# A change to a kernel

A Trainium2 kernel in Tile. Each change is traced through the code before it is run; then its result is given, and at the end why.

## The inputs

From the reference program:

~~~python
D_MODEL = 1024
BATCH = 1
SEQ = 2048
DEPTH = 1
GRID_W = 64
N_HEADS = 8
N_KV_HEADS = 2
HEAD_DIM = 64
GQA_GROUP = N_HEADS // N_KV_HEADS
ATTN_WIDTH = N_HEADS * HEAD_DIM
KV_WIDTH = N_KV_HEADS * HEAD_DIM
LRU_WIDTH = D_MODEL - ATTN_WIDTH
LRU_BLOCKS = 8
LRU_BLOCK = LRU_WIDTH // LRU_BLOCKS
LRU_C = 8.0
LRU_CONV_W = 4
D_FF = 3 * D_MODEL
FFN_CONV_W = 3
Q_BLOCK = 128
ROPE_THETA = 10000.0
EPS = 1e-6
IN_WIDTH = ATTN_WIDTH + 2 * KV_WIDTH + 2 * LRU_WIDTH
kernel_name = "hymba_attn_rglru_convffn_encoder"
_drawn_inputs = setup_inputs
def setup_inputs(seed: int = 0) -> dict:
    key = jax.random.key(seed)
    ks = jax.random.split(key, 32)
    f32 = jnp.float32
    def nrm(k, shape, scale):
        return jax.random.normal(k, shape, f32) * scale
    def gain(k, shape):
        return 1.0 + 0.02 * jax.random.normal(k, shape, f32)
    def lam_init(k):
        u = jax.random.uniform(k, (DEPTH, LRU_WIDTH), f32, 0.9, 0.999)
        a = u ** (1.0 / LRU_C)
        return jnp.log(a) - jnp.log1p(-a)
    L = DEPTH
    return {
        "x": jax.random.normal(ks[0], (BATCH, SEQ, D_MODEL), f32),
        "norm1_g": gain(ks[1], (L, D_MODEL)),
        "w_in": nrm(ks[2], (L, D_MODEL, IN_WIDTH), D_MODEL ** -0.5),
        "q_norm_g": gain(ks[3], (L, HEAD_DIM)),
        "k_norm_g": gain(ks[4], (L, HEAD_DIM)),
        "lru_conv_w": nrm(ks[5], (L, LRU_CONV_W, LRU_WIDTH), LRU_CONV_W ** -0.5),
        "lru_conv_b": nrm(ks[6], (L, LRU_WIDTH), 0.01),
        "wa_f": nrm(ks[7], (L, LRU_BLOCKS, LRU_BLOCK, LRU_BLOCK), LRU_BLOCK ** -0.5),
        "ba_f": nrm(ks[8], (L, LRU_BLOCKS, LRU_BLOCK), 0.01),
        "wx_f": nrm(ks[9], (L, LRU_BLOCKS, LRU_BLOCK, LRU_BLOCK), LRU_BLOCK ** -0.5),
        "bx_f": nrm(ks[10], (L, LRU_BLOCKS, LRU_BLOCK), 0.01),
        "lam_f": lam_init(ks[11]),
        "wa_b": nrm(ks[12], (L, LRU_BLOCKS, LRU_BLOCK, LRU_BLOCK), LRU_BLOCK ** -0.5),
        "ba_b": nrm(ks[13], (L, LRU_BLOCKS, LRU_BLOCK), 0.01),
        "wx_b": nrm(ks[14], (L, LRU_BLOCKS, LRU_BLOCK, LRU_BLOCK), LRU_BLOCK ** -0.5),
        "bx_b": nrm(ks[15], (L, LRU_BLOCKS, LRU_BLOCK), 0.01),
        "lam_b": lam_init(ks[16]),
        "w_out": nrm(ks[17], (L, D_MODEL, D_MODEL), D_MODEL ** -0.5),
        "norm2_g": gain(ks[18], (L, D_MODEL)),
        "w_up": nrm(ks[19], (L, D_MODEL, 2 * D_FF), D_MODEL ** -0.5),
        "up_conv_w": nrm(ks[20], (L, FFN_CONV_W, 2 * D_FF), FFN_CONV_W ** -0.5),
        "up_conv_b": nrm(ks[21], (L, 2 * D_FF), 0.01),
        "w_down": nrm(ks[22], (L, D_FF, D_MODEL), D_FF ** -0.5),
        "final_g": gain(ks[23], (D_MODEL,)),
    }
def setup_inputs(seed=0):
    import zlib
    import numpy as np
    out = dict(_drawn_inputs(seed))
    spreads = {}
    factors = {'norm1_g': 4.126,
     'q_norm_g': 8.0,
     'k_norm_g': 8.0,
     'ba_f': 43.027,
     'bx_f': 40.27,
     'ba_b': 47.772,
     'bx_b': 43.629,
     'norm2_g': 11.763,
     'up_conv_b': 22.38,
     'final_g': 8.447}
    for name, (base, spread) in spreads.items():
        noise = np.random.default_rng([zlib.crc32(name.encode()), seed]).standard_normal(out[name].shape)
        drawn = base * np.exp(spread * noise) if base else spread * noise
        out[name] = __import__('jax').numpy.asarray(drawn.astype(out[name].dtype))
    for name, factor in factors.items():
        out[name] = (out[name] * factor).astype(out[name].dtype)
    return out
~~~

## The kernel

This version passes the check below. Parts that the changes do not touch are left out, as marked.

~~~python
import math
from contextlib import ExitStack
import numpy as np
import concourse.bass as bass
import concourse.tile as tile
from concourse import mybir
from concourse._compat import with_exitstack
F32 = mybir.dt.float32
F32R = mybir.dt.float32r
BF16 = mybir.dt.bfloat16
I32 = mybir.dt.int32
AF = mybir.ActivationFunctionType
ALU = mybir.AluOpType
AX = mybir.AxisListType
PSUM = bass.MemoryType.PSUM
DRAM = bass.MemoryType.DRAM
S = 2048
D = 1024
KT = 8
NB = 4
H = 8
KV = 2
HD = 64
# ... lines 24 to 27 left out
NU = NB * H
def f32(ap):
    return ap.bitcast(F32)
def raw_bits(ap):
    return f32(ap) if ap.dtype == F32R else ap
def advance(g, n):
    for _ in range(n):
        next(g, None)
def tail_part(g, n):
    for _ in range(n):
        next(g, None)
        yield
def chain(*gens):
    for g in gens:
        yield from g
def run_all(*streams):
    live = [[g, 0, n] for g, n in streams if g is not None]
    while live:
        live.sort(key=lambda s: (s[1] + 1) / s[2])
        s = live[0]
        try:
            next(s[0])
            s[1] += 1
        except StopIteration:
            live.remove(s)
def weave(main, n, *sides):
    done = [0] * len(sides)
    for i in range(n):
        next(main, None)
        for j, (g, c, a, z) in enumerate(sides):
            due = min(c, max(0, -(-c * (i + 1 - a) // (z - a))))
            advance(g, due - done[j])
            done[j] = max(due, done[j])
    for _ in main:
        pass
@with_exitstack
def block_kernel(ctx, tc, x, g1, wqkv, wxy, qkg, rope, cw, cb, wg, bg, lam, w_out, g2,
                 w_up, ucw, ucb, w_down, gf, ident, out):
    nc = tc.nc
    ACT, DVE, POOL, PE, SP = nc.scalar, nc.vector, nc.gpsimd, nc.tensor, nc.sync
    def dma(out, in_, eng=SP):
        eng.dma_start(out=raw_bits(out), in_=raw_bits(in_))
    const = ctx.enter_context(tc.tile_pool(name="const", bufs=1))
    dram = ctx.enter_context(tc.tile_pool(name="dram", bufs=1, space=DRAM))
    def load_const(name, shape, src):
# ... lines 73 to 82 stand in the diff
    sig_d = dram.tile([NB * 4, 2, 512], F32, name="sig_d")
    rin_d = dram.tile([NB * 4, 2, 512], F32, name="rin_d")
    last_d = dram.tile([2, 192, 512], F32, name="last_d")
    mx_d = [dram.tile([1, 512], F32R, name=f"mx_d{i}") for i in range(2)]
    x1_d = [dram.tile([4, 128, D], F32, name=f"x1_d{c}") for c in range(NB)]
    h2_d = [dram.tile([128, 2, D], F32R, name=f"h2_d{k}") for k in range(KT)]
    def rsqrt(pool, ss, n, scale, tag):
        v = pool.tile([128, n], F32, tag=f"{tag}v", name=f"{tag}v")
        y = pool.tile([128, n], F32, tag=f"{tag}y", name=f"{tag}y")
        t = pool.tile([128, n], F32, tag=f"{tag}t", name=f"{tag}t")
        DVE.tensor_scalar(v, ss, scale, EPS, ALU.mult, ALU.add)
        DVE.tensor_scalar(t.bitcast(I32), v.bitcast(I32), 1, None, ALU.arith_shift_right)
        DVE.tensor_scalar(y.bitcast(I32), t.bitcast(I32), -1, 0x5F3759DF, ALU.mult, ALU.add)
        for _ in range(3):
            DVE.tensor_tensor(out=t, in0=y, in1=y, op=ALU.mult)
            DVE.scalar_tensor_tensor(out=t, in0=t, scalar=-0.5, in1=v, op0=ALU.mult, op1=ALU.mult)
            DVE.scalar_tensor_tensor(out=y, in0=t, scalar=1.5, in1=y, op0=ALU.add, op1=ALU.mult)
        return y
    def split(hi, lo, src, e_hi, e_lo):
        if e_hi is ACT:
            ACT.activation(out=hi, in_=src, func=AF.Copy)
        elif e_hi is POOL:
            POOL.tensor_scalar(hi, src, 1.0, 1.0, ALU.mult, ALU.mult)
        else:
            DVE.tensor_copy(hi, src)
        e_lo.tensor_tensor(out=lo, in0=src, in1=f32(hi), op=ALU.subtract)
    def transposed_split(ps_pool, src, g, dst, e_hi):
        for k in range(KT):
            tp = ps_pool.tile([128, 512], F32, tag="tp", name="tp")
            for r in range(4):
                PE.transpose(tp[:, r * 128:(r + 1) * 128], src[r][:, k * 128:(k + 1) * 128], idn)
            hi, lo, done = dst(k)
            if e_hi is ACT:
                ACT.activation(out=hi, in_=tp, func=AF.Copy, scale=g[:, k:k + 1])
            else:
                DVE.tensor_scalar(hi, tp, g[:, k:k + 1], None, ALU.mult)
            DVE.scalar_tensor_tensor(out=lo, in0=tp, scalar=g[:, k:k + 1], in1=f32(hi), op0=ALU.mult, op1=ALU.subtract)
# ... lines 120 to 122 left out
    with tc.manual_schedule():
# ... lines 124 to 128 left out
        def opener(stack, side="left"):
            def pool(name, bufs, **kw):
                return stack.enter_context(tc.tile_pool(name=name, bufs=bufs, side=side, **kw))
            return pool
        ph1 = ExitStack()
        pool = opener(ph1)
        hp = pool("hp", 9)
        xp = pool("xp", 4)
        ps_t = pool("ps_t", 2, space=PSUM)
        ps_m = pool("ps_m", 4, space=PSUM)
        phr = ExitStack()
        pool = opener(phr, "right")
        ps_g = pool("ps_g", 2, space=PSUM)
# ... lines 142 to 146 left out
        phy = ExitStack()
        wyp = opener(phy, "right")("b_wy", 1)
        xt, hT = {}, {}
        def load_x(b):
            xt[b] = []
            for r in range(4):
                t = xp.tile([128, D], F32, tag="x", name="x_t")
                dma(out=t, in_=x[(b * 4 + r) * 128:(b * 4 + r + 1) * 128, :])
                xt[b].append(t)
        def prep(b, first, eng):
            for r0 in (0, 2):
                if first:
                    ss = t2p.tile([128, 2], F32, tag="ss", name="ss")
                    for r in (r0, r0 + 1):
                        junk = t2p.tile([128, D], BF16, tag="gy", name="junk")
                        ACT.activation(out=junk, in_=xt[b][r], func=AF.Square, accum_out=ss[:, r - r0:r - r0 + 1])
                        yield
                    y = rsqrt(t2p, ss, 2, 1.0 / D, "r2")
                    DVE.tensor_copy(rstd1[:, b * 4 + r0:b * 4 + r0 + 2], y)
                for r in (r0, r0 + 1):
                    y = rstd1[:, b * 4 + r:b * 4 + r + 1]
                    if eng is ACT:
                        ACT.activation(out=xt[b][r], in_=xt[b][r], func=AF.Copy, scale=y)
                    else:
                        eng.tensor_scalar(xt[b][r], xt[b][r], y, 1.0, ALU.mult, ALU.mult)
                    yield
# ... lines 173 to 179 stand in the diff
                return hi, lo, None
            yield from transposed_split(ps_t, xt.pop(b), g1_s, dst, e_hi)
            if after is not None:
                load_x(after)
        def products(n, mm, done, tg=None, ahead=2):
            if tg is None:
                for i in range(n):
                    for k in range(KT):
# ... lines 188 to 193 left out
            if ahead == 2:
                advance(tg, 2)
# ... lines 196 to 209 left out
            for _ in tg:
# ... lines 211 to 224 left out
        def decay():
# ... lines 226 to 232 left out
            DVE.tensor_scalar(z, y, 2.0, None, ALU.add)
# ... lines 234 to 236 left out
            DVE.tensor_scalar(y, q, 1.0 / 17, 1.0 / 15, ALU.mult, ALU.add)
            for c in (13, 11, 9, 7, 5, 3, 1):
                DVE.tensor_tensor(out=y, in0=y, in1=q, op=ALU.mult)
                DVE.tensor_scalar(y, y, 1.0 / c, None, ALU.add)
            DVE.tensor_tensor(out=y, in0=y, in1=z, op=ALU.mult)
            DVE.tensor_scalar(a1, lam_s, -1.0, 0.0, ALU.mult, ALU.max)
            DVE.scalar_tensor_tensor(out=y, in0=y, scalar=2.0, in1=a1, op0=ALU.mult, op1=ALU.add)
# ... lines 244 to 246 left out
        def lru(s, e, b):
# ... lines 248 to 250 left out
            for c0 in range(0, CT, 2):
                rt, it, us = {}, {}, {}
                both = [(ct, dr) for ct in (c0, c0 + 1) for dr in range(2)]
                def conv(ct):
                    xc = xcs[ct] = t1.tile([128, 512], F32, tag=f"xc{ct}", name="xc")
                    src = lambda j: xr[b, ct][:, o + j - 2:o + j - 2 + n]
                    POOL.tensor_scalar(xc[:, 0:n], src(0), cw_s[:, ct, 0:1], cb_s[:, ct:ct + 1], ALU.mult, ALU.add)
                    for j in range(1, 4):
                        DVE.scalar_tensor_tensor(out=xc[:, 0:n], in0=src(j), scalar=cw_s[:, ct, j:j + 1],
                                                 in1=xc[:, 0:n], op0=ALU.mult, op1=ALU.add)
                def gate(ct, g):
                    ps = ps_g.tile([128, 512], F32, tag="pg", name="pg")
                    PE.matmul(ps[:, 0:n], lhsT=wg_s[:, g, ct, :], rhs=xcs[ct][:, 0:n], start=True, stop=True)
# ... lines 264 to 274 left out
                def powers(ct, dr):
                    r, u, w = rt[ct, dr], us[ct, dr], dr * CT + ct
                    ACT.activation(out=r[:, 0:n], in_=r[:, 0:n], func=AF.Exp, scale=w8n[:, w:w + 1])
                    sq = t2p.tile([128, 512], F32, tag="sq", name="sq")
                    DVE.tensor_tensor(out=sq[:, 0:n], in0=r[:, 0:n], in1=r[:, 0:n], op=ALU.mult)
                    DVE.scalar_tensor_tensor(out=u[:, 0:n], in0=sq[:, 0:n], scalar=1.0, in1=u[:, 0:n],
                                             op0=ALU.add, op1=ALU.mult)
                def store(ct, dr):
# ... lines 283 to 288 left out
                    if dr == 0:
                        hf = t2p.tile([128, 512], F32, tag="hf", name="hf")
                        DVE.tensor_tensor_scan(out=hf[:, 0:n], data0=rt[ct, 0][:, 0:n], data1=i[:, 0:n],
                                               initial=0.0 if s == 0 else st[:, ct:ct + 1],
                                               op0=ALU.mult, op1=ALU.add)
# ... lines 294 to 305 left out
                for n_, q in enumerate(both):
# ... lines 307 to 327 left out
        phx = ExitStack()
        pool = opener(phx)
        wxp = pool("b_wx", 1)
        hpx = [pool("b_hx", 2)]
        gyp = pool("b_gy", 4)
        wx = {}
        def load_w(ct, e_hi=POOL, e_lo=POOL):
# ... lines 335 to 339 left out
            split(hi, lo, raw, e_hi, e_lo)
            wx[ct] = hi, lo
        def project(b, ct0):
            ps = {}
            def mm(i, k):
                if i not in ps:
                    ps[i] = ps_m.tile([128, 512], F32, tag="pm", name="pm")
                w_hi, w_lo = wx[ct0 + i]
                hi, lo = hT[b][k]
                for n, (lh, rh) in enumerate(((w_hi, hi), (w_hi, lo), (w_lo, hi))):
                    PE.matmul(ps[i], lhsT=lh[:, k, :], rhs=rh, start=k == 0 and n == 0, stop=k == KT - 1 and n == 2)
            return ps, mm
        def emit_xr(b, tg, ahead=2):
            ps, mm = project(b, 0)
            def done(ct):
# ... lines 355 to 360 left out
                if b == NB - 1:
# ... lines 362 to 364 left out
        def emit_yr(b):
# ... lines 366 to 370 left out
            def done(ct):
                if b < NB - 1:
# ... lines 373 to 387 left out
        run_all((prep(0, True, DVE), 8))
        load_w(2, ACT, DVE)
        load_w(3, ACT, DVE)
        dma(out=wg_s, in_=wg)
# ... lines 392 to 394 left out
        run_all((emit_xr(0, trans(0, 1, ACT)), 16))
        raws = []
        more = iter([(slice(k, k + 2), slice(0, 512)) for k in range(0, KT, 2)]
                    + [(slice(k, k + 4), slice(512, 768)) for k in range(0, KT, 4)])
        def load_raw():
            cut = next(more, None)
            if cut:
                w = cut[1].stop - cut[1].start
                raws.append(rawp.tile([128, 1024 // w, w], F32, tag="raw", name="raw"))
                dma(out=raws[-1], in_=wqkv[:, cut[0], cut[1]])
        for b in range(NB - 1):
            if b == NB - 2:
# ... lines 407 to 409 left out
            tg = trans(b + 1, (2, 3, 2)[b], ACT)
            weave(emit_yr(b), 16, (prep(b + 1, True, POOL), 9, 0, 8), (side, 17, 0, 16), (tg, 3, 9, 15))
            weave(emit_xr(b + 1, tg, 3), 16, (side, 18, 0, 16))
        phx.close()
        wqp = opener(phx)("a_wq", 1)
        wq_hi = wqp.tile([128, KT, 512], F32R, name="wq_hi")
        wq_lo = wqp.tile([128, KT, 512], F32R, name="wq_lo")
        def split_wq():
            for k in range(0, KT, 2):
                split(wq_hi[:, k:k + 2, :], wq_lo[:, k:k + 2, :], raws.pop(0), ACT, DVE)
                load_raw()
                yield
        tail = lru_of(NB - 1)
        weave(emit_yr(NB - 1), 16, (tail, 34, 0, 16), (prep(2, False, POOL), 4, 4, 16), (split_wq(), 4, 1, 13))
        phy.close()
        phk = ExitStack()
        with ExitStack() as ph:
            pool = opener(ph)
            wp = pool("a_w", 1)
# ... lines 429 to 436 stand in the diff
            wk_lo = wp.tile([128, KT, 256], F32R, name="wk_lo")
            def split_wk():
                for k in range(0, KT, 4):
                    split(wk_hi[:, k:k + 4, :], wk_lo[:, k:k + 4, :], raws.pop(0), ACT, DVE)
                    yield
                DVE.tensor_scalar(qkg_s[:, 0, :], qkg_s[:, 0, :], HD ** -0.5, None, ALU.mult)
            def tables(b):
                cs = s1.tile([128, 2, 4, HD], F32, tag="cs", name="cs")
                dma(out=cs, in_=rope[:, :, b * 4:b * 4 + 4, :])
                tab = s1.tile([128, 2, 2, 4, HD], F32, tag="tab", name="tab")
                for i in range(2):
                    gcos = qkg_s[:, i:i + 1, :].to_broadcast([128, 4, HD])
                    POOL.tensor_tensor(out=tab[:, i, 0], in0=cs[:, 0], in1=gcos, op=ALU.mult)
                    for o in range(2):
                        gs = qkg_s[:, i:i + 1, 32 * (1 - o):32 * (1 - o) + 32].to_broadcast([128, 4, 32])
# ... lines 452 to 467 stand in the diff
                ssk = sp_.tile([128, 8], F32, tag="ssk", name="ssk")
                vhl = s1.tile([128, 4, KV, 128], F32R, tag="vhl", name="vhl")
                ps = {}
                def mm(r, k):
                    if r not in ps:
                        ps[r] = (ps_k or ps_m).tile([128, 512], F32, tag="pm", name="zk")[:, 0:256]
                    hi, lo = hT[b][k]
                    for n, (lh, rh) in enumerate(((hi, wk_hi), (hi, wk_lo), (lo, wk_hi))):
                        PE.matmul(ps[r], lhsT=lh[:, r * 128:(r + 1) * 128], rhs=rh[:, k, :],
                                  start=k == 0 and n == 0, stop=k == KT - 1 and n == 2)
                def done(r):
                    sq = sp_.tile([128, 512], F32, tag="sq", name="sq")
                    ACT.activation(out=sq[:, 0:128], in_=ps[r][:, 0:128], func=AF.Square)
                    ACT.activation(out=zk_t[b][:, r, :], in_=ps[r][:, 0:128], func=AF.Copy)
                    vps = ps[r][:, 128:256].rearrange("p (g d) -> p g d", d=HD)
                    ACT.activation(out=vhl[:, r, :, 64:128], in_=vps, func=AF.Copy)
                    DVE.tensor_reduce(out=ssk[:, r * 2:r * 2 + 2],
                                      in_=sq[:, 0:128].rearrange("p (h d) -> p h d", d=HD), axis=AX.X, op=ALU.add)
                    DVE.tensor_tensor(out=vhl[:, r, :, 0:64], in0=vps, in1=f32(vhl[:, r, :, 64:128]), op=ALU.subtract)
                    if r == 3:
# ... lines 488 to 502 stand in the diff
                                  op=ALU.mult)
                t2 = sp_.tile([128, 4, KV, HD], F32, tag="sq", name="t2")
                z4 = zk_t[b].rearrange("p r (h d) -> p r h d", d=HD)
                for o in range(2):
                    sin = tab[:, 1, 1, :, 32 * o:32 * o + 32].rearrange("p r (u d) -> p r u d", u=1)
                    DVE.tensor_tensor(out=t2[:, :, :, 32 * o:32 * o + 32], in0=z4[:, :, :, 32 * (1 - o):32 * (1 - o) + 32],
                                      in1=sin.to_broadcast([128, 4, KV, 32]), op=ALU.mult)
                cos = tab[:, 1, 0].rearrange("p r (u d) -> p r u d", u=1)
                DVE.tensor_tensor(out=z4, in0=z4, in1=cos.to_broadcast([128, 4, KV, HD]), op=ALU.mult)
# ... lines 512 to 518 stand in the diff
                zq_t[b] = []
                ps = {}
                def mm(r, k):
                    if r not in ps:
                        ps[r] = ps_m.tile([128, 512], F32, tag="pm", name="zq")
                    hi, lo = hT[b][k]
                    for n, (lh, rh) in enumerate(((hi, wq_hi), (hi, wq_lo), (lo, wq_hi))):
                        PE.matmul(ps[r], lhsT=lh[:, r * 128:(r + 1) * 128], rhs=rh[:, k, :],
                                  start=k == 0 and n == 0, stop=k == KT - 1 and n == 2)
                def done(r):
                    sq = sp_.tile([128, 512], F32, tag="sq", name="sq")
                    ACT.activation(out=sq, in_=ps[r], func=AF.Square)
                    z = zps[1 - b % 2].tile([128, 512], F32, tag="zq", name="zq_s")
                    ACT.activation(out=z, in_=ps[r], func=AF.Copy)
                    DVE.tensor_reduce(out=ssq[:, r * 8:r * 8 + 8], in_=sq.rearrange("p (h d) -> p h d", d=HD),
                                      axis=AX.X, op=ALU.add)
                    zq_t[b].append(z)
                    if r % 2:
# ... lines 537 to 551 stand in the diff
                    yield
            tabs = {}
# ... lines 554 to 562 stand in the diff
            weave(kv_proj(3), 16)
            tabs[3] = tables(3)
# ... lines 565 to 594 stand in the diff
        ph1.close()
        phw = ExitStack()
        pool = opener(phw)
        wop = pool("d_w", 1)
        lp = pool("d_l", 2)
        mlps = {1: pool("d_ml", 1)}
        mps = {1: pool("d_m", 1)}
        wo_hi = wop.tile([128, KT, D], F32R, name="wo_hi")
        wo_lo = wop.tile([128, KT, D], F32R, name="wo_lo")
        stb = wop.tile([128, CT], F32, name="stb")
        def split_wo():
            for k in range(KT):
# ... lines 607 to 611 left out
                for j in range(4):
                    cols = slice(j * 256, j * 256 + 256)
                    POOL.tensor_tensor(out=wo_lo[:, k, cols], in0=raw[:, cols], in1=f32(wo_hi[:, k, cols]),
# ... lines 615 to 618 left out
        def mix_parts(v):
            cols = slice(v * 256, (v + 1) * 256)
            def load(ct):
                t = lp.tile([128, 4, 256], F32, tag="l", name="l")
                dma(out=t, in_=lru_d[ct][:, :, cols])
                return t
            def parts(pool, src, t):
                hi = pool.tile([128, 256], F32R, tag=f"mh{t}", name="mh")
                lo = pool.tile([128, 256], F32R, tag=f"ml{t}", name="ml")
                split(hi, lo, src, ACT, DVE)
                return hi, lo
            ld = [load(0), load(1)]
            c, half = divmod(v, 2)
# ... lines 632 to 636 left out
            def lru_part(ct):
                a, bq, hf, gy = (ld[ct][:, i, :] for i in range(4))
                hb = lp.tile([128, 256], F32, tag="hb", name="hb")
                DVE.tensor_tensor_scan(out=hb[:, ::-1], data0=a[:, ::-1], data1=bq[:, ::-1],
                                       initial=0.0 if v == 2 * NB - 1 else stb[:, ct:ct + 1],
                                       op0=ALU.mult, op1=ALU.add)
                DVE.tensor_copy(stb[:, ct:ct + 1], hb[:, 0:1])
                DVE.tensor_tensor(out=hf, in0=hf, in1=hb, op=ALU.add)
                DVE.tensor_tensor(out=hf, in0=hf, in1=gy, op=ALU.mult)
                mix[v, 4 + ct] = parts(mlps[v % 2], hf, ct)
            for ct in (0, 1):
                lru_part(ct)
                ld.append(load(ct + 2))
# ... lines 650 to 656 left out
                yield
            for p in range(4):
                mix[v, p] = parts(mps[v % 2], o4[:, p, :], p)
                yield
            if early:
                lru_part(2)
                yield
                lru_part(3)
# ... lines 665 to 730 stand in the diff
                if u >= NU:
                    return
                g = group(u)
                ps = ps_s.tile([128, 2, 512], F32, tag="s", name="s")
                for h in range(2):
                    keys = slice((2 * i + h) * 128, (2 * i + h + 1) * 128)
                    PE.matmul(ps[:, h], lhsT=ka[g][:, keys], rhs=qa[u], start=True, stop=False)
                    PE.matmul(ps[:, h], lhsT=kb[g][:, keys], rhs=qb[u], start=False, stop=True)
                sps[m] = ps
            def prob(m):
                if m >= 8 * NU:
                    return
                ps = sps.pop(m)
# ... lines 744 to 748 left out
            def prob_lo(m):
                p, p_hi = pfs.pop(m)
# ... lines 751 to 753 left out
            def pv_hi(m):
                u, i = divmod(m, 8)
                p_hi = probs[m][0]
                if i == 0:
                    pa[u] = ps_ab.tile([128, 512], F32, tag="a", name="a")
                    acc[u] = ap_.tile([128, 512], F32, tag="acc", name="acc")
                for h in range(2):
                    kt = 2 * i + h
                    PE.matmul(pa[u], lhsT=vt[:, kt, group(u), 0:128], rhs=p_hi[:, h], start=kt == 0, stop=kt == 15)
                for h in range(2):
                    kt = 2 * i + h
                    if kt in (5, 9, 13, 15):
                        PE.matmul(pb[u], lhsT=ones_r[:, 0:65], rhs=p_hi[:, h], start=False, stop=False)
                    elif kt == 0:
                        POOL.tensor_scalar(acc[u], f32(p_hi[:, h]), 1.0, 1.0, ALU.mult, ALU.mult)
                    else:
                        POOL.tensor_tensor(out=acc[u], in0=acc[u], in1=f32(p_hi[:, h]), op=ALU.add)
            def pv_lo(m):
                u, i = divmod(m, 8)
                p_lo = probs.pop(m)[1]
                if i == 0:
                    pb[u] = ps_ab.tile([65, 512], F32, tag="b", name="b")
                for h in range(2):
                    kt = 2 * i + h
                    PE.matmul(pb[u], lhsT=vt[:, kt, group(u), 64:129], rhs=p_lo[:, h], start=kt == 0, stop=False)
                if i == 7:
                    PE.matmul(pb[u], lhsT=ones, rhs=acc.pop(u), start=False, stop=True)
            def finish(u):
                c, j = order[u]
                p, half = divmod(j, 2)
# ... lines 784 to 787 left out
                ACT.activation(out=e, in_=pa.pop(u), func=AF.Copy)
                yield
                ACT.activation(out=z[0:65], in_=pb.pop(u), func=AF.Copy)
                yield
                dma(out=sig_d[w, half:half + 1, :], in_=z[64:65])
                if u >= NU - 2:
# ... lines 794 to 801 left out
                e0, y, z0 = parts.pop((c, p))
# ... lines 803 to 807 left out
                POOL.tensor_tensor(out=e0, in0=e0, in1=y, op=ALU.add)
# ... lines 809 to 811 left out
                POOL.tensor_tensor(out=e0, in0=e0, in1=z0, op=ALU.add)
# ... lines 813 to 816 left out
                yield
                rr = fp.tile([128, 512], F32, tag="rr", name="rr")
                for half in range(2):
                    dma(out=rr[half * 64:half * 64 + 64], in_=rin_d[w, half:half + 1, :].to_broadcast([64, 512]))
                yield
                yield
                POOL.tensor_tensor(out=e0, in0=e0, in1=rr, op=ALU.mult)
# ... lines 824 to 837 stand in the diff
                for m in range(8 * NU):
                    u, i = divmod(m, 8)
                    if i == 0:
                        load_q(u + 2)
                    if u and i == 0:
                        pv_hi(m - 1)
                        ends = ends[-1:] + [finish(u - 1)]
                    if u and i == 1:
                        pv_lo(m - 2)
                    if i == 4:
                        max_store(u + 1)
                    if i == 5:
                        max_row(u + 1)
# ... lines 851 to 853 left out
                    max_step(m + AHEAD)
# ... lines 855 to 861 left out
                m = 8 * NU
# ... lines 863 to 867 left out
                yield from finish(NU - 1)
            att = attention()
            advance(att, 40)
            run_all((split_wo(), 48), (tail_part(att, 204), 204))
            run_all((att, 18), (mix_parts(2 * NB - 1), 16))
        phk.close()
        phh = ExitStack()
        h2p = opener(phh, "right")("h2", 1)
        phb, phe = ExitStack(), ExitStack()
        pool = opener(phb)
        rpool = opener(phe, "right")
        xp = rpool("d_x", 5)
        ops_.append(pool("d_o", 1))
        mlps[0] = pool("d_ml0", 1)
        mps[0] = pool("d_m0", 1)
        hs = rpool("d_hs", 4)
        sp_ = rpool("d_s", 2)
        ps_t = rpool("d_pt", 4, space=PSUM)
        ps_m = pool("d_pm", 4, space=PSUM)
        h2 = {1: [h2p.tile([128, 2, HALO], F32R, tag=f"h{k}", name="h2") for k in range(KT)]}
        NV = 2 * NB
# ... lines 889 to 893 left out
        def emit_out(v):
            ss = sp_.tile([128, 2], F32, tag="ss", name="ss")
            x1t[v] = []
            for r in range(2):
                n0 = 2 * v + 1 - r
                rows = slice((1 - r) * 128, (2 - r) * 128)
                ps = [ps_m.tile([128, 512], F32, tag="po", name="po") for _ in range(2)]
                x1 = xt.pop(n0)
                for i in range(2):
                    n = 0
                    for k in (4, 5, 6, 7, 0, 1, 2, 3):
                        hi, lo = mix[v, k]
                        for lh, rh in ((hi, wo_hi), (hi, wo_lo), (lo, wo_hi)):
                            PE.matmul(ps[i], lhsT=lh[:, rows], rhs=rh[:, k, i * 512:(i + 1) * 512],
# ... lines 908 to 911 left out
                    cols = slice(i * 512, i * 512 + 512)
                    DVE.tensor_tensor(out=x1[:, cols], in0=ps[i], in1=x1[:, cols], op=ALU.add)
                junk = sp_.tile([128, D], BF16, tag="junk", name="junk")
                ACT.activation(out=junk, in_=x1, func=AF.Square, accum_out=ss[:, r:r + 1])
                dma(out=x1_d[n0 // 4][n0 % 4], in_=x1, eng=ACT)
                x1t[v].append(x1)
                yield
            y = rsqrt(sp_, ss, 2, 1.0 / D, "r2")
            for r in range(2):
                ACT.activation(out=x1t[v][r], in_=x1t[v][r], func=AF.Copy, scale=y[:, r:r + 1])
        def finish_last():
            w = 3
            a, y, b, rr = (hs.tile([128, 512], F32, tag="st", name="fl") for _ in range(4))
            sc = sp_.tile([128, 8], F32, tag="sc", name="sc")
            dma(out=sc, in_=sig_d[w].rearrange("h (p q) -> (h p) q", q=8))
            for half in range(2):
                rows = slice(half * 64, half * 64 + 64)
                for i, t in enumerate((a, y, b)):
# ... lines 930 to 932 left out
            POOL.tensor_tensor(out=a, in0=a, in1=y, op=ALU.add)
            POOL.tensor_tensor(out=a, in0=a, in1=b, op=ALU.add)
# ... lines 935 to 937 left out
            for half in range(2):
                dma(out=rr[half * 64:half * 64 + 64], in_=rin_d[w, half:half + 1, :].to_broadcast([64, 512]))
# ... lines 940 to 943 left out
        def emit_h2(v):
            src = x1t.pop(v)
            for k0 in range(0, KT, 2):
                tp = ps_t.tile([128, 2, 256], F32, tag="tp", name="tp")
                for j in range(2):
                    for r in range(2):
                        PE.transpose(tp[:, j, (1 - r) * 128:(2 - r) * 128],
                                     src[r][:, (k0 + j) * 128:(k0 + j + 1) * 128], idn)
                for j in range(2):
# ... lines 953 to 959 left out
                    ACT.activation(out=hi, in_=tp[:, j], func=AF.Copy, scale=g2_s[:, k:k + 1])
# ... lines 961 to 1015 left out
        with ExitStack() as ph:
# ... lines 1017 to 1071 left out
            def down(i, r):
# ... lines 1073 to 1077 left out
                for j in range(2):
                    cols = slice(j * 512, (j + 1) * 512)
# ... lines 1080 to 1224 left out
def _tables():
# ... lines 1226 to 1229 left out
    cos, sin = np.cos(ang), np.sin(ang)
    tab = np.stack([np.concatenate([cos, cos], 1), np.concatenate([-sin, sin], 1)])
    return np.ascontiguousarray(tab.reshape(2, 16, 128, HD).transpose(2, 0, 1, 3)).astype(np.float32)
def kernel(**inputs):
# ... lines 1234 to 1275 left out
    for name, v in arrays.items():
        v = np.ascontiguousarray(v)
        feed[f"in_{name}"] = v
        args.append(nc.dram_tensor(f"in_{name}", v.shape, mybir.dt.from_np(v.dtype), kind="ExternalInput").ap())
    args.append(nc.dram_tensor("out_0", (S, D), F32, kind="ExternalOutput").ap())
# ... lines 1281 to 1284 left out
~~~

## The check

Each version is built for the chip and then run in the instruction-level simulator with its race detector on. The run must end, and the outputs must be finite and agree with the reference within bounds. A version can fail by a data race, a semaphore race, a deadlock, NaN or inf, wrong values, a read of memory that it has not written, or a refusal by the build. The simulator fills memory that was never written with NaN and refuses most reads of bytes that still belong to an earlier tile. Tile gives a tile its slot at its first write; tiles of one tag take their slots in the order in which the code first writes them, while other ready work may be reordered; a deadlock over slots is found when the kernel is built.

## Change 1, to the kernel above

~~~diff
--- before.py
+++ after.py
@@ -73,10 +73,8 @@
         t = const.tile(shape, F32, name=name)
         dma(out=t, in_=src)
         return t
-    qhi_d = [dram.tile([H * HD, 512], F32R, name=f"qhi_d{c}") for c in range(NB)]
-    qlo_d = [dram.tile([H * HD, 512], F32R, name=f"qlo_d{c}") for c in range(NB)]
-    khi_d = [dram.tile([128, 512], F32R, name=f"khi_d{c}") for c in range(NB)]
-    klo_d = [dram.tile([128, 512], F32R, name=f"klo_d{c}") for c in range(NB)]
+    q_d = [dram.tile([2, H * HD, 512], F32R, name=f"q_d{c}") for c in range(NB)]
+    k_d = [dram.tile([2, 128, 512], F32R, name=f"k_d{c}") for c in range(NB)]
     v_d = [dram.tile([128, 4, KV, 128], F32R, name=f"v_d{c}") for c in range(NB)]
     lru_d = [dram.tile([128, 4, S], F32, name=f"lru_d{ct}") for ct in range(CT)]
     o_d = [dram.tile([4, 128, 512], F32, name=f"o_d{c}") for c in range(NB)]
@@ -173,7 +171,7 @@
         def trans(b, after, e_hi):
             hT[b] = []
             def dst(k):
-                p = hpx[-1] if b % 2 == 0 and k < 2 else hp
+                p = hpx[-1] if b % 2 == 0 and k < (2 if len(hpx) < 2 else 1) else hp
                 hi = p.tile([128, 512], F32R, tag="hi", name="h_hi")
                 lo = p.tile([128, 512], F32R, tag="lo", name="h_lo")
                 hT[b].append((hi, lo))
@@ -429,8 +427,7 @@
             s1 = pool("a_s1", 1)
             sp_ = pool("a_s", 2)
             zps = [pool("a_z", 4)]
-            phz = ExitStack()
-            phh = ExitStack()
+            phz, phh = ExitStack(), ExitStack()
             qkg_s = wp.tile([128, 2, HD], F32, name="qkg_s")
             dma(out=qkg_s, in_=qkg)
             wk_hi = wp.tile([128, KT, 256], F32R, name="wk_hi")
@@ -452,16 +449,6 @@
                         POOL.tensor_tensor(out=tab[:, i, 1, :, 32 * o:32 * o + 32],
                                            in0=cs[:, 1, :, 32 * o:32 * o + 32], in1=gs, op=ALU.mult)
                 return tab
-            def rope_rows(z, y, tab, i, nh):
-                DVE.tensor_tensor(out=z, in0=z, in1=y.to_broadcast([128, nh, HD]), op=ALU.mult)
-                t2 = sp_.tile([128, nh, HD], F32, tag="sq", name="t2")
-                zs = z.rearrange("p h (o d) -> p h o d", o=2)[:, :, ::-1, :]
-                sin = tab[1].rearrange("p (u o d) -> p u o d", u=1, o=2)
-                cos = tab[0].rearrange("p (u d) -> p u d", u=1)
-                POOL.tensor_tensor(out=t2.rearrange("p h (o d) -> p h o d", o=2), in0=zs,
-                                   in1=sin.to_broadcast([128, nh, 2, 32]), op=ALU.mult)
-                DVE.tensor_tensor(out=z, in0=z, in1=cos.to_broadcast([128, nh, HD]), op=ALU.mult)
-                DVE.tensor_tensor(out=z, in0=z, in1=t2, op=ALU.add)
             zq_t, zk_t = {}, {}
             def kv_proj(b, tg=None):
                 zk_t[b] = s1.tile([128, 4, 128], F32, tag="zk", name="zk_s")
@@ -488,15 +475,13 @@
                         dma(out=v_d[b], in_=vhl)
                         zk_t[b, "y"] = rsqrt(sp_, ssk, 8, 1.0 / HD, "r8")
                 yield from products(4, mm, done, tg)
-            def to_dram(zs, hi_d, lo_d):
+            def to_dram(zs, d):
                 tp = ps_t.tile([128, 512], F32, tag="tp", name="tz")
                 for r in range(4):
                     PE.transpose(tp[:, r * 128:(r + 1) * 128], zs[r], idn)
-                th = sp_.tile([128, 512], F32R, tag="th", name="th")
-                tl = sp_.tile([128, 512], F32R, tag="tl", name="tl")
-                split(th, tl, tp, ACT, DVE)
-                dma(out=hi_d, in_=th)
-                dma(out=lo_d, in_=tl)
+                t = sp_.tile([128, 2, 512], F32R, tag="t", name="t")
+                split(t[:, 0], t[:, 1], tp, ACT, DVE)
+                dma(out=d.rearrange("e p q -> p e q"), in_=t)
             def k_rope(b, tab):
                 z = zk_t[b].rearrange("p r (h d) -> p (r h) d", d=HD)
                 DVE.tensor_tensor(out=z, in0=z, in1=zk_t[b, "y"].rearrange("p (h o) -> p h o", o=1).to_broadcast([128, 8, HD]),
@@ -512,7 +497,7 @@
                 DVE.tensor_tensor(out=z4, in0=z4, in1=t2, op=ALU.add)
                 yield
             def k_out(b):
-                to_dram([zk_t[b][:, r, :] for r in range(4)], khi_d[b], klo_d[b])
+                to_dram([zk_t[b][:, r, :] for r in range(4)], k_d[b])
                 yield
             def q_proj(b, tg=None):
                 ssq = sp_.tile([128, 32], F32, tag="ssq", name="ssq")
@@ -537,15 +522,26 @@
                         zq_t[b, r // 2] = rsqrt(sp_, ssq[:, r * 8 - 8:r * 8 + 8], 16, 1.0 / HD, "r16")
                 yield from products(4, mm, done, tg)
             def q_post(b, tab):
-                for r in range(4):
-                    y = zq_t[b, r // 2].rearrange("p (r h o) -> p r h o", r=2, o=1)
-                    z = zq_t[b][r].rearrange("p (h d) -> p h d", d=HD)
-                    rope_rows(z, y[:, r % 2], (tab[:, 0, 0, r, :], tab[:, 0, 1, r, :]), 0, 8)
+                for r0 in (0, 2):
+                    y = zq_t[b, r0 // 2].rearrange("p (r h o) -> p r h o", r=2, o=1)
+                    zs = [zq_t[b][r].rearrange("p (h d) -> p h d", d=HD) for r in (r0, r0 + 1)]
+                    t2 = [sp_.tile([128, 8, HD], F32, tag="sq", name="t2") for _ in range(2)]
+                    for i, z in enumerate(zs):
+                        DVE.tensor_tensor(out=z, in0=z, in1=y[:, i].to_broadcast([128, 8, HD]), op=ALU.mult)
+                        sin = tab[:, 0, 1, r0 + i, :].rearrange("p (u o d) -> p u o d", u=1, o=2)
+                        POOL.tensor_tensor(out=t2[i].rearrange("p h (o d) -> p h o d", o=2),
+                                           in0=z.rearrange("p h (o d) -> p h o d", o=2)[:, :, ::-1, :],
+                                           in1=sin.to_broadcast([128, 8, 2, 32]), op=ALU.mult)
+                    for i, z in enumerate(zs):
+                        cos = tab[:, 0, 0, r0 + i, :].rearrange("p (u d) -> p u d", u=1)
+                        DVE.tensor_tensor(out=z, in0=z, in1=cos.to_broadcast([128, 8, HD]), op=ALU.mult)
+                    for i, z in enumerate(zs):
+                        DVE.tensor_tensor(out=z, in0=z, in1=t2[i], op=ALU.add)
                     yield
             def q_out(b):
                 for p in range(4):
                     to_dram([zq_t[b][r][:, p * 128:(p + 1) * 128] for r in range(4)],
-                            qhi_d[b][p * 128:(p + 1) * 128, :], qlo_d[b][p * 128:(p + 1) * 128, :])
+                            q_d[b][:, p * 128:(p + 1) * 128, :])
                     yield
             def idle(n):
                 for _ in range(n):
@@ -554,9 +550,9 @@
             def load_kv(b):
                 cols = slice(b * 512, (b + 1) * 512)
                 for g in range(KV):
-                    dma(out=ka[g][0:64, cols], in_=khi_d[b][g * 64:(g + 1) * 64, :])
-                    dma(out=ka[g][64:128, cols], in_=klo_d[b][g * 64:(g + 1) * 64, :])
-                    dma(out=kb[g][0:64, cols], in_=khi_d[b][g * 64:(g + 1) * 64, :])
+                    dma(out=ka[g][0:64, cols], in_=k_d[b][0, g * 64:(g + 1) * 64, :])
+                    dma(out=ka[g][64:128, cols], in_=k_d[b][1, g * 64:(g + 1) * 64, :])
+                    dma(out=kb[g][0:64, cols], in_=k_d[b][0, g * 64:(g + 1) * 64, :])
                 dma(out=vt[:, b * 4:(b + 1) * 4, :, 0:128], in_=v_d[b])
             ps_k = None
             weave(q_proj(3), 16, (tail, 35, 0, 16), (split_wk(), 3, 4, 14))
@@ -565,30 +561,97 @@
             phr.close()
             rpool = opener(phk, "right")
             kvp = rpool("c_kv", 1)
-            pool = opener(phz, "right")
-            zps.append(pool("a_z2", 4))
-            ps_k = pool("a_pk", 2, space=PSUM)
-            hpx.append(opener(phh)("a_hx", 2))
+            kc_ = rpool("c_k", 1)
+            qp = rpool("c_q", 3)
+            zps.append(opener(phz, "right")("a_z2", 4))
+            phq = ExitStack()
+            ps_k = opener(phq, "right")("a_pk", 2, space=PSUM)
+            hpx.append(opener(phh)("a_hx", 1))
             ka = [kvp.tile([128, S], F32R, name=f"ka{g}") for g in range(KV)]
             kb = [kvp.tile([65, S], F32R, name=f"kb{g}") for g in range(KV)]
             vt = kvp.tile([128, 16, KV, 130], F32R, name="vt")
             for g in range(KV):
                 POOL.memset(f32(kb[g][64:65, :]), 1.0)
             POOL.memset(f32(vt[:, :, :, 128:130]), 1.0)
+            AHEAD = 12
+            order = [(c, j) for c in range(NB - 1, -1, -1) for j in range(H)]
+            zz = [kc_.tile([128, 4], F32R, name=f"zz{i}") for i in range(2)]
+            ones = kc_.tile([128, 65], F32, name="ones")
+            ones_r = kc_.tile([128, 66], F32R, name="ones_r")
+            qa, qb = {}, {}
+            def load_q(u):
+                if u >= NU:
+                    return
+                c, j = order[u]
+                a = qp.tile([128, 512], F32R, tag="qa", name="qa")
+                bq = qp.tile([65, 512], F32R, tag="qb", name="qb")
+                hd = slice(j * 64, (j + 1) * 64)
+                dma(out=a[0:64], in_=q_d[c][0, hd, :])
+                dma(out=a[64:128], in_=q_d[c][0, hd, :])
+                dma(out=bq[0:64], in_=q_d[c][1, hd, :])
+                qa[u], qb[u] = a, bq
+            POOL.memset(ones, 0.0)
+            POOL.memset(ones[:, 64:65], 1.0)
+            POOL.memset(f32(ones_r), 0.0)
+            POOL.memset(f32(ones_r[:, 64:65]), 1.0)
+            def group(u):
+                return order[u][1] // 4
+            mxt = [kc_.tile([128, 4, 4], F32, name=f"mxt{i}") for i in range(2)]
+            def max_step(m):
+                u, i = divmod(m, 8)
+                if u >= NU:
+                    return
+                qt, kp = divmod(i, 2) if u else (i % 4, i // 4)
+                kp = 1 - kp
+                if m >= AHEAD:
+                    pair = ps_mx.tile([128, 2, 512], F32, tag="mx", name="mx")
+                for i2 in (1, 0):
+                    kc = 2 * kp + i2
+                    ps = pair[:, i2] if m >= AHEAD else ps_m.tile([128, 512], F32, tag="pm", name="mx")
+                    PE.matmul(ps, lhsT=qa[u].rearrange("p (q t) -> p t q", t=4)[:, qt],
+                              rhs=ka[group(u)][:, kc * 512:(kc + 1) * 512], start=True, stop=True)
+                    if m < AHEAD:
+                        DVE.tensor_reduce(out=mxt[u % 2][:, qt, kc:kc + 1], in_=ps, axis=AX.X, op=ALU.max)
+                if m >= AHEAD:
+                    DVE.tensor_reduce(out=mxt[u % 2][:, qt, 2 * kp:2 * kp + 2], in_=pair, axis=AX.X, op=ALU.max)
+                if i == 7:
+                    DVE.tensor_reduce(out=zz[u % 2], in_=mxt[u % 2], axis=AX.X, op=ALU.max, negate=True)
+            def max_store(u):
+                if u < NU:
+                    dma(out=mx_d[u % 2].rearrange("o (p t) -> (o p) t", t=4), in_=zz[u % 2])
+            def max_row(u):
+                if u < NU:
+                    dma(out=qb[u][64:65, :], in_=mx_d[u % 2])
+            def load_k(b):
+                load_kv(b)
+                yield
+            def prefill():
+                for m in range(AHEAD):
+                    max_step(m)
+                    if m == 7:
+                        max_store(0)
+                    yield
             for b in (2, 1):
-                post = chain(k_rope(b + 1, tabs[b + 1]), q_post(b + 1, tabs[b + 1]), k_out(b + 1), idle(3), q_out(b + 1))
-                run_all((q_proj(b, trans(b, b - 1, ACT)), 16), (post, 14))
+                weave(q_proj(b, trans(b, b - 1, ACT)), 16,
+                      (chain(k_rope(b + 1, tabs[b + 1]), k_out(b + 1), q_post(b + 1, tabs[b + 1])), 4, 0, 14))
                 load_kv(b + 1)
                 tabs[b] = tables(b)
-                run_all((kv_proj(b), 16), (prep(b - 1, False, ACT), 4))
+                weave(kv_proj(b), 16, (q_out(b + 1), 4, 0, 14), (prep(b - 1, False, ACT), 4, 2, 14))
+            phq.close()
+            ps_mx = opener(phk, "right")("c_pmx", 1, space=PSUM)
             ps_k = None
-            run_all((kv_proj(0, trans(0, None, ACT)), 16), (chain(k_rope(1, tabs[1]), q_post(1, tabs[1]), k_out(1)), 6))
+            weave(kv_proj(0, trans(0, None, ACT)), 16,
+                  (chain(k_rope(1, tabs[1]), k_out(1), q_post(1, tabs[1])), 4, 0, 14))
             load_kv(1)
             tabs[0] = tables(0)
-            run_all((q_proj(0), 16), (chain(q_out(1), k_rope(0, tabs[0]), k_out(0)), 6))
-            load_kv(0)
-            run_all((q_post(0, tabs[0]), 4))
-            run_all((q_out(0), 4))
+            load_q(0)
+            load_q(1)
+            pre, post = prefill(), q_post(0, tabs[0])
+            weave(q_proj(0), 16, (chain(k_rope(0, tabs[0]), k_out(0), load_k(0)), 3, 0, 3), (q_out(1), 4, 3, 11),
+                  (pre, 8, 4, 16), (post, 1, 9, 10))
+            advance(post, 1)
+            max_row(0)
+            run_all((q_out(0), 4), (pre, 4))
             phh.close()
             phz.close()
         phx.close()
@@ -665,66 +728,14 @@
                 yield
         with ExitStack() as ph:
             pool = opener(ph)
-            kc_ = pool("c_k", 1)
-            qp = pool("c_q", 3)
             pp = pool("c_p", 2)
             php = pool("c_ph", 4)
             plp = pool("c_pl", 3)
             ap_ = pool("c_acc", 2)
             fp = pool("c_f", 1)
             fp2 = pool("c_f2", 2)
-            ps_mx = pool("c_pmx", 1, space=PSUM)
+            ps_ab = pool("c_pab", 1, space=PSUM)
             ps_s = pool("c_ps", 2, space=PSUM)
-            ps_ab = pool("c_pab", 1, space=PSUM)
-            order = [(c, j) for c in range(NB - 1, -1, -1) for j in range(H)]
-            zz = [kc_.tile([128, 4], F32R, name=f"zz{i}") for i in range(2)]
-            ones = kc_.tile([128, 65], F32, name="ones")
-            ones_r = kc_.tile([128, 66], F32R, name="ones_r")
-            qa, qb, mxt = {}, {}, {}
-            def load_q(u):
-                if u >= NU:
-                    return
-                c, j = order[u]
-                a = qp.tile([128, 512], F32R, tag="qa", name="qa")
-                bq = qp.tile([65, 512], F32R, tag="qb", name="qb")
-                hd = slice(j * 64, (j + 1) * 64)
-                dma(out=a[0:64], in_=qhi_d[c][hd, :])
-                dma(out=a[64:128], in_=qhi_d[c][hd, :])
-                dma(out=bq[0:64], in_=qlo_d[c][hd, :])
-                qa[u], qb[u] = a, bq
-            POOL.memset(ones, 0.0)
-            POOL.memset(ones[:, 64:65], 1.0)
-            POOL.memset(f32(ones_r), 0.0)
-            POOL.memset(f32(ones_r[:, 64:65]), 1.0)
-            load_q(0)
-            load_q(1)
-            def group(u):
-                return order[u][1] // 4
-            def max_step(m):
-                u, i = divmod(m, 8)
-                if u >= NU:
-                    return
-                qt, kp = divmod(i, 2) if u else (i % 4, i // 4)
-                kp = 1 - kp
-                if i == 0:
-                    mxt[u] = ap_.tile([128, 4, 4], F32, tag="mxt", name="mxt")
-                if m < 8 and m % 3:
-                    ps = ps_s.tile([128, 2, 512], F32, tag="s", name="mx")
-                else:
-                    ps = ps_mx.tile([128, 2, 512], F32, tag="mx", name="mx")
-                for i2 in (1, 0):
-                    kc = 2 * kp + i2
-                    PE.matmul(ps[:, i2], lhsT=qa[u].rearrange("p (q t) -> p t q", t=4)[:, qt],
-                              rhs=ka[group(u)][:, kc * 512:(kc + 1) * 512], start=True, stop=True)
-                DVE.tensor_reduce(out=mxt[u][:, qt, 2 * kp:2 * kp + 2], in_=ps, axis=AX.X, op=ALU.max)
-                if i == 7:
-                    DVE.tensor_reduce(out=zz[u % 2], in_=mxt.pop(u), axis=AX.X, op=ALU.max, negate=True)
-            def max_store(u):
-                if u < NU:
-                    dma(out=mx_d[u % 2].rearrange("o (p t) -> (o p) t", t=4), in_=zz[u % 2])
-            def max_row(u):
-                if u < NU:
-                    dma(out=qb[u][64:65, :], in_=mx_d[u % 2])
             sps, pfs, probs, acc, pa, pb, parts = {}, {}, {}, {}, {}, {}, {}
             def score(m):
                 u, i = divmod(m, 8)
@@ -824,14 +835,7 @@
                 yield
                 dma(out=o_d[c][p], in_=e0)
                 yield
-            AHEAD = 12
             def attention():
-                for m in range(8):
-                    max_step(m)
-                max_store(0)
-                max_row(0)
-                for m in range(8, AHEAD):
-                    max_step(m)
                 score(0)
                 prob(0)
                 ends = []
~~~

### Trace

1. Hunks, in order.
 - DRAM: `qhi_d`/`qlo_d`, `khi_d`/`klo_d` become `q_d` [2,512,512] and `k_d` [2,128,512].
 - `trans`: one hi/lo pair from `hpx[-1]` once `hpx` has two pools.
 - `phz, phh` on one line. `rope_rows` removed.
 - `to_dram`: one tile `t` [128,2,512] and one DMA. `k_out`, `q_out`, `load_kv` renamed to match.
 - `q_post`: two steps of two rows, two `t2` tiles of tag `sq`.
 - Pools `c_k`, `c_q` on the right, `a_hx` with 1 buffer, `a_pk` in `phq`, `c_pmx` on the right. Max code moved up; `mxt` is two fixed tiles; steps below 12 use `ps_m`. New weaves and `prefill`.
 - Attention: those pools and the prefill leave; `ps_ab` now precedes `ps_s`.

2. Do the new DRAM shapes match their transfers? `d.rearrange("e p q -> p e q")` is [128,2,512], as is `t`. For q, `q_d[b][:, p*128:(p+1)*128, :]` is [2,128,512]. The SBUF side steps partitions in dim 0 only. Plane 0 is hi and plane 1 lo. `load_kv` puts plane 0 in `ka[0:64]` and `kb[0:64]`, plane 1 in `ka[64:128]`; `load_q` puts plane 0 twice in `qa` and plane 1 in `qb`. The products are the old ones.

3. `split(t[:, 0], t[:, 1], tp, ACT, DVE)`: ACT reads PSUM and writes SBUF; DVE has one PSUM input. Both are legal. Tag `t` has 2 slots of 4096 bytes, against th and tl at 2×2048 each, so `a_s` keeps its size while `phr` is still open.

4. `q_post`: could the in-place cos multiply overtake the POOL read of `z`? They touch the same tile, so the tracked WAR holds DVE back. Both `sq` slots are taken, and no yield lies between their allocation and the adds, so no other `sq` tile can come between. POOL writes t2[0], then t2[1], neither depending on the later adds. The y view [128,8,1] broadcasts to [128,8,64]; y[:, i] is row r0+i. Two yields, and nothing follows the last.

5. Trips of the loop. For b=2, the chain has 1+1+2 = 4 steps; due = ceil(4(i+1)/14) gives 1 at i=0, 2 at 3, 3 at 7, 4 at 10. K rope, k out and both halves of `q_post(3)` are emitted before `load_kv(3)` and before `tables(2)` reuses the single `tab` slot. `q_out(3)` reaches 4 at i=13 and `prep(1)` reaches 4 at i=13.

6. Can `q_proj(2)` claim an `r16y` slot before `q_post(3)` has read both old ones? That would block DVE on its own later instruction. The schedule of `products` with a `tg` is left out. The old code gives a bound: `kv_proj(0, trans(0...))` ran with a six-step chain whose sixth step was `k_out(1)`, reading the one-slot `zk`. A `done` writing `zk` far before the end would have needed that slot too early. So the `done` calls of the `tg` form fall at the end, after i=10. The new chain puts `k_out(1)` at i=3, earlier than before, which widens the margin for `zk`.

7. The zq pools: b=3 uses `zps[0]`, b=2 `zps[1]`, b=1 `zps[0]`, b=0 `zps[1]`. `q_out(3)` ends inside `kv_proj(2)`, before `q_proj(1)`; `q_out(2)` ends inside `kv_proj(1)`, before `q_proj(0)`. No slot is claimed while an unissued reader remains.

8. `hT` with one extra pair: hT[3] takes 8 of 9 `hp` slots. hT[2] takes 1 in `a_hx` and 7 in `hp`; 6 of those need slots whose last readers are the earlier matmuls of `kv_proj(3)`. hT[1] takes 8, hT[0] takes 1+7. Every awaited reader was issued earlier on PE, so one pair suffices.

9. Last weave. `load_q(0)`, `load_q(1)` read q_d[3], written by `q_out(3)`. The first side (3,0,3) runs `k_rope(0)`, `k_out(0)`, `load_k(0)` at i=0,1,2. `q_out(1)` runs in i=3..10. `pre` (8,4,16) gives 1 at i=4, 2 at 5, 3 at 7, 4 at 8, 5 at 10, 6 at 11, 7 at 13, 8 at 14. So steps m=0..7 come after all four `load_kv` calls; m=0 reads columns 1536:2048 then 1024:1536, m=4 to 7 read kc 1 and 0. `max_store(0)` runs at m=7, before `max_row(0)`. The final `run_all` issues m=8..11.

10. `post` at i=9 needs zq rows 0,1 and `zq_t[0, 0]`. In the form without `tg`, row 1 ends with the eighth step, and a `done` resumed after its yield falls at i=8. The second half follows `weave`, which drains main. The exact yield lines are left out; i=9 leaves one step of room.

11. PSUM tag `pm`, 4 slots: zq row 1 stays open over i=4..7 while m=0,1,2 take six tiles. Does the fifth tile wait for the open zq tile, whose later matmuls sit behind it on PE? A strict ring would hang. But slots come from a free pool at first write, and m=0's tiles are released by DVE reduces already issued, so the fifth waits for a reduce. Two short tiles and one open zq tile need 3 of 4 slots. Bank separation holds, since live tiles never share a bank, as the Trainium skill's "PSUM — Partial Sum Buffer" asks for different engines.

12. PSUM banks: 2 `ps_t` + 4 `ps_m` + 2 `ps_k` = 8; `phq` closes before `c_pmx` takes 2, again 8. Attention: 2+2+4 = 8. Steps with m≥12 use `ps_mx`, defined by then; the later rebinding of `ps_m` reaches no step below 12.

13. SBUF just after `phr` closes, bytes per partition. Left: hp 36864, xp 16384, wq 32768, a_w 16896, a_s1 12288, a_s 2×6592=13184, a_z 8192, a_hx 4096; sum 140672. Right: kv 49408, c_k 128+64+288+288=768, c_q 12288, a_z2 8192; sum 70656. Total 211328 against about 208 KiB left after the descriptor scratch ("SBUF — State Buffer" of the Trainium skill). That leaves about 1,500 for `const`: idn 512 and small gain, rstd and edge columns. The full list is left out; printed parts fit. Two `a_hx` buffers would not have.

14. Pool order: on the right, a_z2 is above c_q, c_k, kvp and `phz` closes first; in PSUM `a_pk` goes before `c_pmx`. On the left, `phh` closes before `ph`. Stack order holds.

15. `mxt` and `zz` reuse: u+2's first write at attention step 8u+4 follows u's final reduce. u+2's `zz` comes at step 8u+11, after `max_store(u)`. For u=1, m=8..11 fill qt 0,1 and attention's m=12..15 fill qt 2,3 of the same tile before the reduce at i=7. Every mxt column is written before it is read. The removed prefill in `attention()` had no yields, so `advance(att, 40)` keeps its meaning.

16. Weighing: no certain fault was met. What remains is the thin SBUF margin (a build refusal) and slot choice in `pm` (a deadlock). The riskiest new access is `max_step(4..7)` reading ka columns 0:1024 during `q_proj(0)`; `(chain(k_rope(0, tabs[0]), k_out(0), load_k(0)), 3, 0, 3)` closes it. The forecast is a pass.

Verdict before the run: it passes the check (chance of passing: 80 in 100).

### Result

The version passed the check.

## Why change 1 passed

A near version deadlocked:

~~~text
DeadlockException: Deadlock detected!
Tile sq_4373 (needed by I-4374, InstActivation from kernel.py::515) is waiting for a slot of tag 'sq' (without tag= or offset=, a tile's tag is its name) of pool 'a_s' (bufs=2); all of that tag's slots are held by t2_4349, t2_4350.
Tile mx_4401 (needed by I-4402, InstMatmult from kernel.py::612) is waiting for a slot of tag 'pm' of pool 'ps_m' (bufs=4); all of that tag's slots are held by mx_4378, mx_4381, zq_4321, zq_4388.
If the tiles on a line above must be live at the same time, raise bufs= for their tag or give some of them another tag.
  line 1286, in kernel: with tile.TileContext(nc) as tc:
~~~

From that version to this one:

~~~diff
--- before.py
+++ after.py
@@ -533,5 +533,4 @@
                                            in0=z.rearrange("p h (o d) -> p h o d", o=2)[:, :, ::-1, :],
                                            in1=sin.to_broadcast([128, 8, 2, 32]), op=ALU.mult)
-                    yield
                     for i, z in enumerate(zs):
                         cos = tab[:, 0, 0, r0 + i, :].rearrange("p (u d) -> p u d", u=1)
@@ -635,5 +634,5 @@
             for b in (2, 1):
                 weave(q_proj(b, trans(b, b - 1, ACT)), 16,
-                      (chain(k_rope(b + 1, tabs[b + 1]), k_out(b + 1), q_post(b + 1, tabs[b + 1])), 6, 0, 14))
+                      (chain(k_rope(b + 1, tabs[b + 1]), k_out(b + 1), q_post(b + 1, tabs[b + 1])), 4, 0, 14))
                 load_kv(b + 1)
                 tabs[b] = tables(b)
@@ -643,5 +642,5 @@
             ps_k = None
             weave(kv_proj(0, trans(0, None, ACT)), 16,
-                  (chain(k_rope(1, tabs[1]), k_out(1), q_post(1, tabs[1])), 6, 0, 14))
+                  (chain(k_rope(1, tabs[1]), k_out(1), q_post(1, tabs[1])), 4, 0, 14))
             load_kv(1)
             tabs[0] = tables(0)
@@ -650,6 +649,6 @@
             pre, post = prefill(), q_post(0, tabs[0])
             weave(q_proj(0), 16, (chain(k_rope(0, tabs[0]), k_out(0), load_k(0)), 3, 0, 3), (q_out(1), 4, 3, 11),
-                  (pre, 8, 4, 16), (post, 2, 9, 13))
-            advance(post, 2)
+                  (pre, 8, 4, 16), (post, 1, 9, 10))
+            advance(post, 1)
             max_row(0)
             run_all((q_out(0), 4), (pre, 4))
~~~

The risk is a foreign `sq` tile entering between the two `t2` tiles of `q_post` and the adds that free them. Tag `sq` in `a_s` has two slots, and `done(r)` in `q_proj` takes one. The passing version has no `yield` between the `t2` writes and `in1=t2[i], op=ALU.add`, so the adds are issued before any later `sq`.

The near version had that `yield`, with `(post, 2, 9, 13)`. Its first part ran at i=9 and its second at i=11, after main and after the prefill. Counting ids from `t2_4350`: four operations, six matmuls, six ids for one max step, six matmuls, then `sq_4373`. So `done(2)` came at i=11, with both slots held by `t2_4349, t2_4350`.

The likely cycle: the ACT Square I-4374 waits for the adds. They stand on DVE behind the `tensor_reduce` of that same `sq`, which waits for the Square. The reduces of `mx_4378` and `mx_4381` stand behind it too, and ACT has not emptied `zq_4321`, so `mx_4401` finds `pm` full.

The rule comes from the message and the stated slot behaviour: under `tc.manual_schedule()`, a slot's releasing instruction must not sit behind one that waits for that slot when no other slot of the tag can come free.

The trace in hindsight. The forecast was right. Step 4 decided it: "no yield lies between their allocation and the adds".

Step 5: "`q_out(3)` reaches 4 at i=13" is false: ceil(4·11/14)=4 at i=10. "`prep(1)` reaches 4 at i=13" is false: ceil(4·10/12)=4 at i=11. Step 9: "`q_out(1)` runs in i=3..10" is false: its fourth step is at i=9. Step 10: "a `done` resumed after its yield falls at i=8" is false: the ids put `done(2)` at i=11, hence `done(1)` at i=7.

Step 6 (the `tg` form), step 10 and step 13 rested on left-out lines. The pass settles the doubts about space and `pm` slots for the build and simulator; no chip run is shown.

To carry over. When a generator is woven with others over shared pool tags, check whether a `yield` lies between filling a tag's last slot and issuing the instructions that free it, and if one does, compute the side's step numbers against the main stream's next tile of that tag.
